# A change to a kernel

A Trainium2 kernel in raw Bass. Each change is traced through the code before it is run; then its result is given, and at the end why.

## The inputs

From the reference program:

~~~python
D_MODEL = 1024
BATCH = 1
SEQ = 256
DEPTH = 2
NSA_HEADS = 8
NSA_GROUPS = 2
NSA_HPG = NSA_HEADS // NSA_GROUPS
NSA_DK = 64
NSA_DV = 64
CMP_BLOCK = 32
CMP_STRIDE = 16
SLC_BLOCK = 64
N_SELECT = 16
WINDOW = 512
MLA_HEADS = 8
MLA_NOPE = 64
MLA_ROPE = 32
MLA_V = 64
MLA_Q_RANK = 384
MLA_KV_RANK = 256
ROPE_THETA = 10000.0
D_FF = 2816
N_MOD = 9
Q_BLOCK = 128
NORM_EPS = 1e-6
IN_SPLITS = (
    NSA_HEADS * NSA_DK,
    NSA_GROUPS * NSA_DK,
    NSA_GROUPS * NSA_DV,
    NSA_GROUPS * NSA_DK,
    NSA_GROUPS * NSA_DV,
    NSA_GROUPS * NSA_DK,
    NSA_GROUPS * NSA_DV,
    3 * NSA_HEADS,
    MLA_Q_RANK,
    MLA_KV_RANK,
    MLA_ROPE,
    2 * D_MODEL,
)
IN_TOTAL = sum(IN_SPLITS)
N_MIXERS = 2
N_A_LAYERS = (DEPTH + 1) // 2
N_B_LAYERS = DEPTH // 2
RMS_EPS = 1e-6
LRU_WIDTH = D_MODEL
LRU_HEADS = 4
LRU_BLOCK = LRU_WIDTH // LRU_HEADS
CONV_WIDTH = 4
LRU_C = 8.0
RWKV_HEAD = 64
RWKV_HEADS = D_MODEL // RWKV_HEAD
DECAY_LORA = 64
AAA_LORA = 64
GATE_LORA = 128
def setup_inputs(seed=0):
    out = dict(first_inputs(seed))
    for name, value in second_inputs(seed + 1).items():
        if name != "x":
            out[name + "_2"] = value
    return out
def setup_inputs(seed=0):
    import zlib
    import numpy as np
    out = dict(_drawn_inputs(seed))
    spreads = {}
    factors = {'cmpk_pe': 3.374,
     'mla_q_norm': 8.0,
     'mla_kv_norm': 5.332,
     'a_conv_b_2': 2.81,
     'a_gate_b_2': 8.0,
     'b_w1_2': 8.0,
     'b_w2_2': 8.0,
     'b_a0_2': 2.907,
     'b_a1_2': 2.999,
     'b_a2_2': 3.08,
     'b_gn_b_2': 33.685,
     'a_b_in_2': 3.126,
     'b_gn_g_2': 2.667}
    for name, (base, spread) in spreads.items():
        noise = np.random.default_rng([zlib.crc32(name.encode()), seed]).standard_normal(out[name].shape)
        drawn = base * np.exp(spread * noise) if base else spread * noise
        out[name] = __import__('jax').numpy.asarray(drawn.astype(out[name].dtype))
    for name, factor in factors.items():
        out[name] = (out[name] * factor).astype(out[name].dtype)
    return out
~~~

## The kernel

This version passes the check below. Parts that the changes do not touch are left out, as marked.

~~~python
import numpy as np
import concourse.bass as bass
from concourse import mybir
from contextlib import ExitStack
F32 = mybir.dt.float32
F32R = mybir.dt.float32r
ALU = mybir.AluOpType
ACT = mybir.ActivationFunctionType
AX = mybir.AxisListType
P = 128
D = 1024
S = 256
KD = D // P
QT = S // P
# ... lines 15 to 23 left out
NCMP = S // CMP_STRIDE - CMP_BLOCK // CMP_STRIDE + 1
NOPE, ROPE = 64, 32
# ... lines 26 to 36 left out
RH, RN = 16, 64
CH = 64
NCH = S // CH
LEVELS = 6
# ... lines 41 to 53 left out
def constant_columns():
    t = np.arange(S)
    c = {}
    c["ident"] = np.eye(P)
# ... lines 58 to 61 left out
    fold[NOPE:] = np.tile(np.eye(ROPE), (2, 2))
    c["fold"] = fold
    inv = np.float32(10000.0) ** (-np.arange(half, dtype=np.float32) / np.float32(half))
    ang = np.arange(S, dtype=np.float32)[None, :] * inv[:, None].astype(np.float32)
# ... lines 66 to 80 left out
    a, b = np.arange(CH)[:, None], np.arange(CH)[None, :]
    two = lambda m: np.concatenate([m, m], 0).reshape(P, -1)
    c["before"], c["upto"], c["eye"] = two(a < b), two(a <= b), two(a == b)
    c["levels"] = two(np.stack([(a >> n + 1 == b >> n + 1) & (a >> n & 1 == 0) & (b >> n & 1 == 1)
                                for n in range(LEVELS)], 1))
    c["within"] = np.tile((t % CH != 0).astype(float), (P, 1))
    c["head_of"] = np.kron(np.eye(2), np.ones((RN, 1)))
    return {k: v.astype(np.float32) for k, v in c.items()}
def packed(parts):
    at, n = {}, 0
    for k, w in parts:
        at[k] = (n, n + w)
        n += w
    return at, n
CONSTS = constant_columns()
ATTN = [k for k in CONSTS if k == "turn" or k.startswith(("causal", "alibi", "cmp"))]
DELTA = ["before", "upto", "eye", "levels", "within"]
# ... lines 98 to 111 left out
    def __init__(self, both):
        self.both = both
    def __getitem__(self, i):
        return self.both[:, i]
    def __iter__(self):
        return iter((self.both[:, 0], self.both[:, 1]))
FILLED = ("square_sums", "rstd", "head_sums", "head_spread", "chunk_used")
SHARED = {"root_part": "root", **{n: "bank_filled" for n in FILLED},
# ... lines 120 to 126 stand in the diff
        self.counts, self.events, self.sems = {}, {}, {}
        self.fixed = False
        self.taken = 0
    def sem(self, name):
        if name not in self.sems:
            self.sems[name] = self.ctx.enter_context(self.nc.semaphore(name))
        return self.sems[name]
    def did(self, name, key, also=(), by=1):
        kind = "bank_filled" if name.endswith("_raw") else SHARED.get(name, name)
        self.counts[kind] = self.counts.get(kind, 0) + by
        for event in ((name, key), *also):
            assert event not in self.events, event
            self.events[event] = (kind, self.counts[kind], self.taken)
        return self.sem(kind), by
    def of(self, name, key):
        if self.seen is None:
            return self.sem("first_writing"), 1
        sem, count, taken = self.seen[(name, key)]
        if (name, key) in self.events:
            taken = self.events[(name, key)][2]
        if not self.fixed:
            self.taken = max(self.taken, taken)
        return self.sem(sem), count
def program(nc, dram, out, seen, stream):
    ctx = ExitStack()
    with ctx:
        led = Ledger(nc, ctx, seen)
        did, of = led.did, led.of
        order = []
        kinds, split_no = [], {}
        def ahead(taken):
            free, taken = taken % 1 > 0, int(taken)
            last, n, cut = None, taken if free else max(taken - 1, 0), 0
            while n < len(kinds):
                if n >= taken and (cut == AHEAD + free or last is not None and n - last >= RING):
                    break
                if last is None:
                    last = n
# ... lines 165 to 189 left out
        stat = sb("stat", [P, 4, QT * RH])
# ... lines 191 to 194 left out
        heap = sb("heap", [P, HEAP])
# ... lines 196 to 224 left out
        key_tok = take(QT * 2 * ROPE).rearrange("p (t c) -> p t c", t=QT)
# ... lines 226 to 229 left out
        bank = ctx.enter_context(nc.psum_tensor("banks", [P, 8, 512], F32))
# ... lines 231 to 260 left out
        def by_head(i, n=1):
            return slots(i, n * KD * S).rearrange("p (q h m t) -> p q h m t", q=QT, h=RH, m=n)
        ar = slots(1, 2 * KD * S).rearrange("p (m k t) -> p m k t", m=2, k=KD)
        bt, kt_, v_t, g_t, bonus = slot[3:8]
        spare = nc.alloc_sbuf_tensor_at("spare", [P, KD * S], F32, offset=free_at)
        by_units = lambda x: x.rearrange("p (q h t) -> p q h t", q=QT, h=RH)
        xn_flat = xn[:, :, :].rearrange("p k t -> p (k t)")
        lab = by_units(xn_flat)
        b_rb, a_qv, pu = by_head(8, 2), by_head(10, 2), by_head(3, 2)
        k_tm, v_tm = by_head(12)[:, :, :, 0, :], by_head(13)[:, :, :, 0, :]
        lak, lrk = by_units(spare[:, :]), by_head(5)[:, :, :, 0, :]
        xit, xi, mi = by_head(1)[:, :, :, 0, :], by_head(3)[:, :, :, 0, :], by_head(4)[:, :, :, 0, :]
        yi = by_units(spare[:, :])
# ... lines 274 to 276 left out
        eh = [slice(0, CH), slice(CH, 2 * CH)]
# ... lines 278 to 282 left out
        xs_t = {j: (slot[3], slot[4])[at] for j, at in XS_AT.items()}
# ... lines 284 to 286 left out
        wide = {n: slots(i, QT * RH * RN) for n, i in (("kk", 5), ("bonus", 11), ("mean", 4), ("var", 5))}
        rkr_t, exp_plus = xn, slot[10]
# ... lines 289 to 291 left out
        def sum_tile(n, what, f):
            if what == SUM_A:
                return (sq if isinstance(n, int) else t_sq)[:, f, :]
            at = min(f, 1) + (f - 1) % 3 * (f > 0)
            if n == 6:
                return latent_n[:, at, :]
            return slot[10][:, (4 if what == SUM_C else 0) + at, :]
# ... lines 299 to 324 left out
        def cols(b, w=S, at=0):
            return bank[:, b, at:at + w]
        ident, ones, eps = const("ident"), const("ones"), const("eps")
# ... lines 328 to 352 left out
        GATE_PARTS = [(0, 2), (KD, KD + 2), (2, KD), (KD + 2, 2 * KD)]
# ... lines 354 to 377 left out
        def _(pe):
            led.taken, led.fixed = 0, True
            readers = {}
            def refill(*banks):
                for b in banks:
                    for event in readers.pop(b, ()):
                        pe.wait_ge(*of(*event))
# ... lines 385 to 394 left out
            def mm3(o, w, j, x, first, last):
                (wh, wl), (xh, xl) = w, x
                ks = slice(j * P, (j + 1) * P)
                mm(o, wl[:, ks], xh, first, False)
                mm(o, wh[:, ks], xl, False, False)
                return mm(o, wh[:, ks], xh, False, last)
            def mm_wide(b, w, j, x, k, first, last):
                (wh, wl), ks = w, slice(j * P, (j + 1) * P)
                mm(bank[:, b, :].rearrange("p (h t) -> p h t", h=2), wh[:, ks], x.both[:, :, k, :], first, False)
                return mm(cols(b), wl[:, ks], x.both[:, 0, k, :], False, last)
# ... lines 405 to 408 left out
            def mm(o, w, r, first, last):
                return nc.tensor.matmul(o, w, r, start=first, stop=last)
            def hold(b, n):
                refill(b)
                for _ in range(n):
                    mm(cols(b, P), ident, ident, True, True)
# ... lines 415 to 428 left out
            def squares_sum(n, k, kn, tts=range(QT)):
# ... lines 430 to 432 left out
                src = sq if isinstance(n, int) else t_sq
# ... lines 434 to 581 left out
            def mix(l, s, norm, next_norm):
# ... lines 583 to 608 left out
                at = 0
# ... lines 610 to 645 left out
                for t in range(QT):
                    pe.wait_ge(*of("key_tok", (l, t)))
# ... lines 648 to 748 left out
                def unit_transpose(u):
# ... lines 750 to 753 left out
                    for j in range(HPG):
                        for k in range(-(-w // P)):
                            n = min(P, w - k * P)
                            c = (j % 2) * S + k * P
                            mn = nc.tensor.transpose(bank[0:n, 4 + j // 2, c:c + P],
                                                     scores_of(u)[:, j, k * P:k * P + n], ident)
                    mn.then_inc(*did("prob_t_raw", (l, u)))
                    readers[4] = readers[5] = [("prob_t", (l, u))]
                def values(i):
                    q, us = PV[i]
                    refill(value_bank(i, 0), value_bank(i, 1))
# ... lines 765 to 790 left out
                def merge(m):
                    b = merge_bank(m)
                    refill(b)
# ... lines 794 to 821 left out
                for c in range(4):
                    for name, x, first in (("w_a", oa_hl, 0), ("w_b", ob_hl, 2)):
                        w, *used = cut(name, l * 4 + c)
                        if c == 0:
                            for i in range(first, first + 2):
# ... lines 827 to 882 left out
            def mem_values(i):
                for e in range(2):
                    bs = [2 * e, 2 * e + 1]
                    refill(*bs)
# ... lines 887 to 898 left out
            def cross(i):
# ... lines 900 to 904 left out
                for q in range(QT):
                    refill(4 + 2 * q, 5 + 2 * q)
# ... lines 907 to 915 left out
                for q in range(QT):
                    refill(4 + 2 * q, 5 + 2 * q)
                    pe.wait_ge(*of("mem_probs", (i, q)))
                    for h in range(MH):
                        for k in range(QT):
                            c = (h % 2) * S + k * P
                            mn = nc.tensor.transpose(bank[:, 4 + 2 * q + h // 2, c:c + P],
                                                     sc2[:, q, h, k * P:(k + 1) * P], ident)
# ... lines 924 to 928 left out
                for q in range(QT):
                    refill(2 * q, 2 * q + 1)
# ... lines 931 to 951 left out
            def head_sums(name, src, ready):
                refill(6)
                for k in range(KD):
                    pe.wait_ge(*of(ready, k))
                    for t in range(QT):
                        mn = mm(bank[:, 6, t * RH + 2 * k:t * RH + 2 * k + 2],
                                src[:, k, t * P:(t + 1) * P], const("head_of"), True, True)
                mn.then_inc(*did("head_sums", name))
                readers[6] = [("head_sums_read", name)]
            def head_spread(name, wait=0, at=0):
# ... lines 962 to 964 left out
                for k in range(KD):
                    b = at + k // 2
                    if k % 2 == 0:
                        refill(b)
                    for t in range(QT):
                        c = t * RH + 2 * k
                        mn = mm(cols(b, P, (k % 2) * S + t * P), wide[name][:, c * RN:(c + 2) * RN], ident,
# ... lines 972 to 975 left out
            def delta_mixer(i):
# ... lines 977 to 1005 left out
                head_sums("kk", kk_sq, "kk_sq")
                lora_up(5, P)
                pe.wait_ge(*of("xs_lower", (0, KD - 1)))
                for f, (name, n, done, readers_of) in enumerate(items(0)):
                    project(name, n, xs_hl[0], done, readers_of)
                    if f == 4:
                        head_spread("kk", at=4)
# ... lines 1013 to 1024 left out
            def delta_core():
                for k in range(KD):
                    pe.wait_ge(*of("rkv", (2, k)))
                for m, src in enumerate((v_t, ar[:, 0], bt, kt_)):
                    for q in range(QT):
                        b = 2 * (q % 2)
                        refill(b, b + 1)
                        for k in range(KD):
                            mn = nc.tensor.transpose(bank[:, b + k // 4, k % 4 * P:(k % 4 + 1) * P],
                                                     src[:, k, q * P:(q + 1) * P], ident)
                        mn.then_inc(*did("tm_raw", (m, q)))
                        readers[b] = readers[b + 1] = [("tm", (m, q))]
                    if m == 0:
                        head_spread("bonus", at=4)
                        pe.wait_ge(*of("ar", 0))
                        pe.wait_ge(*of("k_scaled", KD - 1))
                for n in range(4):
                    q, b = n // 2, 4 * (1 - n % 2)
                    refill(*range(b, b + 4))
                    for j in range(4):
                        k = 4 * (n % 2) + j
                        for m, src in enumerate((bt, kt_)):
                            for e in range(2):
# ... lines 1048 to 1055 stand in the diff
                def in_pairs(b, lhs, rhs, q, done, w=CH):
                    n = 512 // w
                    half = RH // 2
                    for first in range(2):
                        for j in range(half):
                            for e in range(2):
                                h = j + half * (first ^ e)
# ... lines 1063 to 1097 stand in the diff
                    pe.wait_ge(*of("inv_t", (LEVELS - 1, q)))
                    pe.wait_ge(*of("lakv", q))
                    pe.wait_ge(*of("tm", (1, q)))
                    in_pairs(b, xit, lambda e, q, h: a_qv[e, q, h, :, :], q, ("pu_raw", q), P)
                    readers[b] = readers[b + 1] = [("pu_front", q)]
                    readers[b + 2] = readers[b + 3] = [("pu_back", q)]
                def unit(c):
                    return eh[c % 2], c // 2
# ... lines 1106 to 1110 left out
                def gain(cs, bs):
                    refill(*bs)
                    for k in range(KD):
                        for p in range(2):
                            h = 2 * k + p
                            for m in range(2):
                                for c, b in zip(cs, bs):
# ... lines 1118 to 1120 left out
                                    mn = mm(bank[eh[p], b, k * CH:(k + 1) * CH], x, y, m == 0, m == 1)
# ... lines 1122 to 1125 left out
                refill(2, 3, 4, 5)
                for k in range(KD):
                    for p in range(2):
                        h = 2 * k + p
                        for c in (1, 2):
                            e, q = unit(c)
                            mn = mm(bank[eh[p], 2 * c + k // 4, k % 4 * P:(k % 4 + 1) * P], pu[e, q, h, 0, :],
# ... lines 1133 to 1137 left out
                refill(7)
                e, q = unit(3)
                for k in range(KD):
                    for p in range(2):
                        h = 2 * k + p
                        mn = mm(bank[eh[p], 7, k * CH:(k + 1) * CH], pu[e, q, h, 0, :], b_rb[e, q, h, 1, :],
# ... lines 1144 to 1146 left out
                def own(cs, bs):
                    refill(*bs)
                    for k in range(KD):
                        for p in range(2):
                            h = 2 * k + p
                            for m in range(2):
                                for c, b in zip(cs, bs):
# ... lines 1154 to 1156 left out
                                    mn = mm(bank[eh[p], b, k * CH:(k + 1) * CH], x, y, m == 0, m == 1)
# ... lines 1158 to 1160 left out
                def through(c, lhs, rhs, b, done):
                    for first in range(2):
                        for j in range(KD // 2):
                            for p in range(2):
                                k = j + KD // 2 * (first ^ p)
                                mn = mm(bank[eh[p], b + k // 4, j * CH:(j + 1) * CH],
                                        lhs(eh[p], k), rhs(eh[p], k), True, True)
                    mn.then_inc(*did(done, c))
                own((0, 1), (0, 1))
                for c in (1, 2):
                    b = 2 if c == 1 else 4
                    refill(b, b + 1)
# ... lines 1173 to 1178 left out
                for c in range(1, NCH):
                    b = 2 * (c - 1)
                    refill(b, b + 1)
                    pe.wait_ge(*of("y_read", c))
                    pe.wait_ge(*of("state", c))
                    ts = slice(c * CH, (c + 1) * CH)
                    through(c, lambda e, k: state[e, c, k, :], lambda e, k: y_read[e, k, ts], b, "y_state_raw")
# ... lines 1186 to 1197 left out
        def _(dve):
# ... lines 1199 to 1223 left out
            def due(name, key):
                event = of(name, key)
                if not starting[0]:
                    work_ahead(ahead(int(led.taken)))
                return event
# ... lines 1229 to 1232 left out
            def lower(dst, k, src, upper, done, also=()):
                dve.wait_ge(*due(*upper))
                V.tensor_tensor(dst[1][:, k, :], src, dst[0][:, k, :].bitcast(F32), ALU.subtract
# ... lines 1236 to 1650 left out
            def delta_mixer(i):
# ... lines 1652 to 1662 left out
                dve.wait_ge(*due("head_root", "kk"))
                step(V.tensor_scalar(stat[:, 0, :], stat[:, 0, :], 1e-12, None, ALU.max))
                step(V.reciprocal(stat[:, 0, :], stat[:, 0, :]))
                widen("kk", 0)
# ... lines 1667 to 1671 left out
                for b in range(4):
                    dve.wait_ge(*due("head_spread", ("kk", b)))
                    dve.wait_ge(*due("kk", 2 * b + 1))
                    ks, ps = pair(4 + b)
                    ks = slice(2 * b, 2 * b + 2)
                    V.tensor_tensor(kk_t[:, ks, :], kk_t[:, ks, :], ps, ALU.mult).then_inc(
                        *did("head_used", ("kk", b)))
                dve.wait_ge(*due("exp_plus", 0))
# ... lines 1680 to 1686 left out
                dve.wait_ge(*due("kk_a", 3))
                step(V.tensor_tensor(bt, aa_t, kt_, ALU.mult), [("b_scaled", 0)])
                dve.wait_ge(*due("rkv", (2, 2)))
                step(V.tensor_tensor(ar[:, 1], r_t, exp_plus, ALU.mult))
                dve.wait_ge(*due("rkv", (2, 3)))
                dve.wait_ge(*due("exp_before", 0))
                V.scalar_tensor_tensor(ar[:, 0], kk_t, -1.0, sg_t, ALU.mult, ALU.mult).then_inc(*did("ar", 0))
                dve.wait_ge(*due("head_sums", "bonus"))
                step(V.tensor_copy(stat[:, 1, :], bank[:, 6, 0:QT * RH]), [("head_sums_read", "bonus")])
# ... lines 1696 to 1703 left out
                def used(name, m, out_t, src, op):
                    for b in range(4):
                        dve.wait_ge(*due("head_spread", (name, b)))
                        ks, ps = pair(b)
                        V.tensor_tensor(out_t[:, ks, :], src[:, ks, :], ps, op).then_inc(
                            *did("head_used", (name, b)))
                dve.wait_ge(*due("head_sums", "mean"))
                step(V.tensor_scalar(stat[:, 2, :], bank[:, 6, 0:QT * RH], 1.0 / RN, None, ALU.mult),
# ... lines 1712 to 1715 left out
                step(V.tensor_scalar(stat[:, 3, :], bank[:, 6, 0:QT * RH], 1.0 / RN, GN_EPS, ALU.mult, ALU.add),
# ... lines 1717 to 1731 left out
            def delta_core():
                def of_heads(x, n):
                    return x.rearrange("p q (k r) t -> p q r k t", r=2)[:, n // 2, :, 4 * (n % 2):4 * (n % 2) + 4, :]
                def mask(name):
                    return const(name).unsqueeze(1).unsqueeze(1).broadcast_to((P, 2, 4, CH))
                for n in range(4):
                    b = 4 * (1 - n % 2)
                    dve.wait_ge(*due("mats_raw", n))
                    ps = bank[:, b:b + 4, :].rearrange("p (r b) (k m w t) -> p m w r (b k) t", r=2, k=2, m=2, w=2)
                    V.tensor_copy(of_heads(lab, n), ps[:, 0, 0]).then_inc(*did("lab", n))
                    V.tensor_tensor(of_heads(lak, n), ps[:, 1, 0], mask("before"), ALU.mult).then_inc(
                        *did("mats_part", (n, 0)))
                    V.tensor_tensor(of_heads(lrk, n), ps[:, 1, 1], mask("upto"), ALU.mult).then_inc(
                        *did("mats_part", (n, 1)))
                    V.tensor_tensor(of_heads(b_rb[:, :, :, 1, :], n), ps[:, 0, 1], mask("upto"), ALU.mult).then_inc(
                        *did("mats_part", (n, 2), also=[("mats", n)]))
                def unit_banks(b):
# ... lines 1749 to 1767 stand in the diff
                    V.tensor_copy(pu[:, q, 8:16], bank[:, b:b + 2, :].rearrange("p b (h m t) -> p (b h) m t", m=2, t=CH)
                                  ).then_inc(*did("pu_back", q))
                def chunk_bank(b):
                    return bank[:, b, :].rearrange("p (k t) -> p k t", t=CH)
                def decay_of(c):
                    return bcast(w_end[:, :, c], CH)
                dve.wait_ge(*due("gain_raw", (0, 1)))
# ... lines 1775 to 1778 left out
                both = lambda c: bank[:, 2 * c:2 * c + 2, :].rearrange("p b (k m t) -> p m (b k) t", m=2, t=CH)
                eye = bcast_mid(const("eye"), KD)
                V.tensor_tensor(carry[:, 1], both(1)[:, 0], eye, ALU.add).then_inc(*did("carry", 1))
                V.tensor_tensor(carry[:, 2], both(2)[:, 0], eye, ALU.add).then_inc(*did("carry", 2))
                for c in (1, 2):
                    ts = slice(c * CH, (c + 1) * CH)
                    V.tensor_tensor(y_read[:, :, ts], both(c)[:, 1], ar[:, 1, :, ts], ALU.add).then_inc(
# ... lines 1786 to 1788 left out
                for c in (1, 2):
                    b = 2 if c == 1 else 4
                    dve.wait_ge(*due("step_raw", c))
                    ps = bank[:, b:b + 2, 0:S].rearrange("p b (k t) -> p b k t", t=CH)
                    at = lambda x: x.rearrange("p (b k) t -> p b k t", b=2)
                    step(V.tensor_tensor(at(state[:, c + 1]), ps, at(decay_of(c)), ALU.mult), [("step_scaled", c)])
# ... lines 1795 to 1800 left out
                    if c == 1:
                        ts = slice(3 * CH, 4 * CH)
                        dve.wait_ge(*due("y_read_raw", 3))
                        V.tensor_tensor(y_read[:, :, ts], chunk_bank(7), ar[:, 1, :, ts], ALU.add).then_inc(
                            *did("y_read", 3))
                for c in range(1, NCH):
                    b = 2 * (c - 1)
                    ts = slice(c * CH, (c + 1) * CH)
                    dve.wait_ge(*due("y_state_raw", c))
                    dve.wait_ge(*due("own", c))
                    ps = bank[:, b:b + 2, 0:S].rearrange("p b (k t) -> p b k t", t=CH)
                    x = xn[:, :, ts].rearrange("p (b k) t -> p b k t", b=2)
# ... lines 1813 to 1833 left out
        def _(act):
# ... lines 1835 to 1837 left out
            def work_ahead(upto):
                led.fixed = True
                for n in range(worked[0], upto):
                    worked[0] = n + 1
                    if kinds[n] == "cut":
# ... lines 1843 to 1846 left out
                        A.activation(w_hi[:, j % SPLITS, :], ring[:, n % RING, :], ACT.Copy).then_inc(
                            *did("weight_upper", j))
                led.fixed = False
            def due(name, key):
                event = of(name, key)
                if not starting[0]:
                    work_ahead(ahead(led.taken))
                return event
            def upper(dst, k, src, ready, done):
                act.wait_ge(*due(*ready))
                A.activation(dst[0][:, k, :], src, ACT.Copy).then_inc(*did(*done))
            def gain_square(n, f, src, gain):
                if f > 3:
                    act.wait_ge(*due("sum_added", (n, SUM_B, f - 3)))
                A.activation(sum_tile(n, SUM_B, f), src, ACT.Square, scale=gain).then_inc(
# ... lines 1862 to 1886 left out
            def ffn(s):
                for f in range(KF + 2):
                    if f < KF:
# ... lines 1890 to 1893 left out
                        A.activation(gu[:, f % 4], bank[:, b:b + 2, S:2 * S], ACT.Copy).then_inc(
# ... lines 1895 to 1906 left out
            def mix(l, s):
                for i in range(KQ + KKV):
                    act.wait_ge(*due("in_raw", (l, i)))
                    A.activation(latent[:, i, :], cols(held["in_raw", (l, i)]), ACT.Copy).then_inc(*did("latent", (l, i)))
                    A.activation(wk[:, i, :], cols(held["in_raw", (l, i)]), ACT.Square).then_inc(*did("squares", (("m", l), i)))
                for i in range(2, 4):
                    act.wait_ge(*due("in_raw", (l, 5 + i)))
                    A.activation(kv_t[:, i, :], cols(held["in_raw", (l, 5 + i)]), ACT.Copy).then_inc(*did("kv_attn", (l, i)))
                root_of(("m", l), (QRANK, KVRANK))
                for i in range(HPG):
                    act.wait_ge(*due("in_raw", (l, 9 + i)))
                    A.activation(q_t[:, i, :], cols(held["in_raw", (l, 9 + i)]), ACT.Copy, scale=DK ** -0.5).then_inc(
                        *did("q", (l, i)))
                act.wait_ge(*due("tok_raw", (l, 2)))
                for t in range(QT):
                    A.activation(vsw[:, t, :], cols(held["tok_raw", (l, t)], 2 * P), ACT.Copy).then_inc(
# ... lines 1923 to 1925 left out
                    A.activation(key_tok[:, t, 0:ROPE], cols(held["tok_raw", (l, t)], ROPE, 2 * P + 3 * HEADS), ACT.Copy
                                 ).then_inc(*did("key_copied", (l, t)))
                    for e in range(2):
                        A.activation(key_tok[:, t, ROPE + e * HALF:ROPE + (e + 1) * HALF],
                                     cols(held["tok_raw", (l, t)], HALF, 2 * P + 3 * HEADS + (1 - e) * HALF), ACT.Copy
                                     ).then_inc(*did("key_swapped", (l, t, e), also=[("key_tok", (l, t))] if e else []))
                act.wait_ge(*due("key_raw", l))
                A.activation(rope_k[NOPE:P, :], bank[NOPE:P, held["key_raw", l], 0:S], ACT.Copy).then_inc(
                    *did("rope_key", l))
                for j in range(HEADS // 4):
                    act.wait_ge(*due("uk_raw", (l, j)))
                    for e in range(2):
                        A.activation(kh[0:DK, 4 * j + e:4 * j + 4:2, :],
                                     bank[DK * e:DK * e + DK, held["uk_raw", (l, j)], :].rearrange(
                                         "p (h t) -> p h t", h=2), ACT.Copy).then_inc(
# ... lines 1941 to 1944 left out
                def query(p2):
                    act.wait_ge(*(of if p2 < 2 else due)("uq_raw", (l, p2)))
                    A.activation(qh[:, 2 * p2:2 * p2 + 2, :],
                                 bank[:, 4 + p2, :].rearrange("p (h t) -> p h t", h=2), ACT.Copy,
# ... lines 1949 to 1960 left out
                def merge(m):
                    act.wait_ge(*due("merge_raw", (l, m)))
                    A.activation(gm[:, m, :], cols(merge_bank(m)), ACT.Copy).then_inc(*did("merge", (l, m)))
                def back(u):
                    kind, g, q = UNITS[u]
                    n, kk = (NCMP, 1) if kind == "cmp" else (P, q + 1)
# ... lines 1967 to 1969 left out
                    A.activation(probs_of(u)[0:n, :, 0:kk, :],
                                 bank[0:n, 4:6, :].rearrange("p b (j k q) -> p (b j) k q", j=2, k=2)[:, :, 0:kk, :],
                                 ACT.Copy).then_inc(*did("prob_t", (l, u)))
                def out_t(i):
# ... lines 1974 to 1976 left out
                    for g in range(GROUPS):
                        r = slice(DK * g, DK * g + DK)
                        A.activation(o[r, :, q * P:(q + 1) * P],
                                     bank[r, value_bank(i, g), :].rearrange("p (j q) -> p j q", j=HPG), ACT.Copy
                                     ).then_inc(*did("attn_upper", (l, i, g)))
                def merge_gate(part):
                    if part == 0:
                        act.wait_ge(*due("merge", (l, MERGE - 1)))
                    first, end = GATE_PARTS[part]
                    a = gm[:, first:end, :]
# ... lines 1987 to 2040 left out
            def evac(raw, key, dst, done, func=ACT.Copy, ps=None, **more):
# ... lines 2042 to 2093 left out
            def cross(i):
# ... lines 2095 to 2105 left out
                for e in range(2):
                    act.wait_ge(*due("mem_v_raw", (i, e)))
                    b = held["mem_v_raw", (i, e)]
                    A.activation(v2[:, :, e * 512:(e + 1) * 512], bank[:, b:b + 2, :], ACT.Copy).then_inc(
                        *did("mem_v", (i, e)))
                for q in range(QT):
                    act.wait_ge(*due("mem_prob_t_raw", (i, q)))
                    A.activation(pt2[:, q, 0:2, :, :],
                                 bank[:, 4 + 2 * q, :].rearrange("p (j k q) -> p j k q", j=2, k=2),
                                 ACT.Copy).then_inc(*did("mem_prob_t_a", (i, q)))
                for q in range(QT):
                    act.wait_ge(*due("mem_out_raw", (i, q)))
                    A.activation(o2_hl[0][:, :, q * P:(q + 1) * P],
                                 bank[:, 2 * q:2 * q + 2, :].rearrange("p b (f q) -> p (b f) q", f=4),
                                 ACT.Copy).then_inc(*did("mem_out_upper", (i, q)))
                mixed((i, 1), (i, 3), ln(i, 3))
            def mlp(i):
                for j in range(KF2 // 2 + 2):
                    if j < KF2 // 2:
# ... lines 2125 to 2128 left out
                        A.activation(up2[:, j % 4], bank[:, b:b + 2, S:2 * S], ACT.Copy).then_inc(
                            *did("up2_half", (i, j)))
                    if j >= 2:
                        f = 2 * (j - 2)
                        act.wait_ge(*due("hidden2", (i, j - 2)))
                        A.activation(hid2_hl[0][:, f:f + 2, :], up2[:, (j - 2) % 4], ACT.Copy).then_inc(
# ... lines 2135 to 2137 left out
            def delta_mixer(i):
# ... lines 2139 to 2158 left out
                lora(4, RN, ACT.Copy)
# ... lines 2160 to 2162 left out
                for f in range(KD):
# ... lines 2164 to 2166 left out
                    A.activation(k_t[:, f, :], ps, ACT.Copy).then_inc(*did("rkv", (1, f)))
# ... lines 2168 to 2175 left out
                act.wait_ge(*due("head_sums", "kk"))
                A.activation(stat[:, 0, :], bank[:, 6, 0:QT * RH], ACT.Sqrt).then_inc(
                    *did("head_root", "kk", also=[("head_sums_read", "kk")]))
# ... lines 2179 to 2184 left out
                for f in range(KD):
                    if f == 0:
                        act.wait_ge(*due("decay_sum", KD - 1))
                        A.activation(kt_, xn[:, :, :], ACT.Exp, scale=E_HALF).then_inc(*did("exp_minus", 0))
                        A.activation(exp_plus, xn[:, :, :], ACT.Exp, scale=-E_HALF).then_inc(*did("exp_plus", 0))
                    elif f == 2:
                        act.wait_ge(*due("before_sum", KD - 1))
                        A.activation(sg_t, sg_t, ACT.Exp, scale=-E_HALF)
                        act.wait_ge(*due("exp_plus", 0))
                        A.activation(w_end[:, :, :], exp_plus.rearrange("p k (c t) -> p k c t", t=CH)[:, :, :, CH - 1],
                                     ACT.Copy).then_inc(*did("exp_before", 0))
# ... lines 2196 to 2207 left out
            def delta_core():
                for m, dst in enumerate((v_tm, a_qv[:, :, :, 0, :], b_rb[:, :, :, 0, :], k_tm)):
                    for q in range(QT):
                        b = 2 * (q % 2)
                        act.wait_ge(*due("tm_raw", (m, q)))
                        A.activation(dst[:, q], bank[:, b:b + 2, :].rearrange("p b (h t) -> p (b h) t", t=CH),
                                     ACT.Copy).then_inc(*did("tm", (m, q)))
                def unit_banks(b):
# ... lines 2216 to 2226 stand in the diff
                    A.activation(pu[:, q, 0:8], bank[:, b:b + 2, :].rearrange("p b (h m t) -> p (b h) m t", m=2, t=CH),
                                 ACT.Copy).then_inc(*did("pu_front", q))
                for cs, bs in (((0, 1), (0, 1)), ((2, 3), (6, 7))):
                    act.wait_ge(*due("own_raw", cs))
                    for c, b in zip(cs, bs):
                        A.activation(xn[:, :, c * CH:(c + 1) * CH],
                                     bank[:, b, :].rearrange("p (k t) -> p k t", t=CH), ACT.Copy).then_inc(
                            *did("own", c))
# ... lines 2235 to 2266 left out
        def _(pool):
# ... lines 2268 to 2315 left out
            for i in range(DEPTH):
                if i == 1:
# ... lines 2318 to 2321 left out
                    for k in range(KD):
                        pool.wait_ge(*of("rkv", (1, k)))
                        G.tensor_tensor(kk_t[:, k, :], k_t[:, k, :], vec("k_k", k).broadcast_to((P, S)), ALU.mult).then_inc(
                            *did("kk", k))
                    for k in range(KD):
# ... lines 2327 to 2329 left out
                        pool.wait_ge(*of("kk", k))
                        pool.wait_ge(*of("k_gain", k))
                        G.tensor_tensor(k_t[:, k, :], k_t[:, k, :], k_gain[:, k, :], ALU.mult).then_inc(
                            *did("k_mixed", k))
                    for b in range(4):
                        pool.wait_ge(*of("head_used", ("kk", b)))
                        ks = slice(2 * b, 2 * b + 2)
                        G.tensor_tensor(aa_t[:, ks, :], kk_t[:, ks, :], aa_t[:, ks, :], ALU.mult).then_inc(
                            *did("kk_a", b))
                    pool.wait_ge(*of("b_scaled", 0))
# ... lines 2340 to 2352 stand in the diff
                sums((i, 1))
                added((i, 1))
                sums((i, 2))
                for q in range(QT):
                    pool.wait_ge(*of("mem_rden", (i, q)))
                    G.tensor_tensor(sc2[:, q], sc2[:, q], bcast(den[:, q, :], S), ALU.mult).then_inc(
                        *did("mem_probs", (i, q)))
                sums((i, 3))
# ... lines 2361 to 2451 left out
~~~

## The check

Each version is built for the chip and then run in the instruction-level simulator with its race detector on. The run must end, and the outputs must be finite and agree with the reference within bounds. A version can fail by a data race, a semaphore race, a deadlock, NaN or inf, wrong values, a read of memory that it has not written, or a refusal by the build. The simulator fills memory that was never written with NaN and refuses most reads of bytes that still belong to an earlier tile. The race detector takes semaphore waits and drains, with what follows from them, as order. Queue order serves between TensorE's matmuls and transposes, except in the row-tile case below; on another engine it does not order a compute instruction's write after an earlier compute instruction's read, whatever the distance. It also counts as data races, when nothing orders them, two engines on one PSUM bank and 32-partition quadrant, reads included; two matmuls from different row tiles of one tiling mode into one bank and quadrant; and two Pool instructions in which different Q7 cores both read or both write the same 16 partitions, the cores being counted from each operand's start partition. A wait on an engine's compute instruction covers its earlier compute instructions. Most reads of SBUF or PSUM bytes last written under another tensor's name are refused, padding included.

## Change 1, to the kernel above

~~~diff
--- before.py
+++ after.py
@@ -120,7 +120,17 @@
           **{n: "half_copied" for n in ("gate_up_half", "up2_half", "mixed_half")},
           **{n: "halves_added" for n in ("gate_up", "up2", "mixed")},
           "xs_part": "xs_upper", "mu_rest": "gain_product", "k_gain": "lora_out", "k_mixed": "kk",
-          "kk_a": "kk", "key_copied": "key_tok", "key_swapped": "key_tok", "exp_before": "exp_plus"}
+          "kk_a": "kk", "key_copied": "key_tok", "key_swapped": "key_tok", "exp_before": "exp_plus", "inv_t_copied": "y_inv"}
+def turn_of(n):
+    return 0 if n % 2 else 4
+def y_bank(n, q):
+    return turn_of(n) ^ (0 if q == 0 else 4 if n == 1 else 6)
+def t_bank(n, q):
+    return turn_of(n) ^ (4 if q else 2)
+def i_bank(n, q):
+    return turn_of(n) ^ (4 * (n == LEVELS - 1) + 2 * q)
+def inv_t_done(n, q):
+    return ("inv_t_copied" if q == 0 and n else "inv_t"), (n, q)
 class Ledger:
     def __init__(self, nc, ctx, seen):
         self.nc, self.ctx, self.seen = nc, ctx, seen
@@ -1048,8 +1058,14 @@
                                 ts = slice(q * P + e * CH, q * P + (e + 1) * CH)
                                 for p in range(2):
                                     at = j % 2 * S + m * P
-                                    mn = mm(bank[eh[e], b + 2 * p + j // 2, at:at + P], src[eh[p], k, ts],
-                                            ar[eh[p], :, k, ts], True, True)
+                                    b2 = b + 2 * p + j // 2
+                                    if m == 0 and p == 1:
+                                        for w in range(2):
+                                            mn = mm(bank[eh[e ^ 1 ^ w], b2, at + w * CH:at + (w + 1) * CH],
+                                                    src[eh[p], k, ts], ar[eh[p], w, k, ts], True, True)
+                                    else:
+                                        mn = mm(bank[eh[e], b2, at:at + P], src[eh[p], k, ts],
+                                                ar[eh[p], :, k, ts], True, True)
                     mn.then_inc(*did("mats_raw", n))
                     for bb in range(b, b + 4):
                         readers[bb] = [("mats", n)]
@@ -1063,35 +1079,65 @@
                                 mn = mm(bank[eh[e], b + h // n, h % n * w:(h % n + 1) * w],
                                         lhs[eh[e], q, h, :], rhs(eh[e], q, h), True, True)
                     mn.then_inc(*did(*done))
+                def in_quads(outs, last):
+                    for first in range(2):
+                        for j in range(RH // 4):
+                            for f in range(2):
+                                for e in range(2):
+                                    h = 2 * j + f + RH // 2 * (first ^ e)
+                                    for b, flip, lhs, rhs in outs:
+                                        mn = mm(bank[eh[e ^ (f & flip)], b + h // 8, h % 8 * CH:(h % 8 + 1) * CH],
+                                                lhs(eh[e], h), rhs(eh[e], h), True, True)
+                    mn.then_inc(*did(*last))
+                lakv_bank = 0, 6
+                xi_bank, xit_bank = (4, 2), (6, 4)
                 for q in range(QT):
-                    b = 4 + 2 * q
+                    b, bt2 = xi_bank[q], xit_bank[q]
+                    refill(b, b + 1, bt2, bt2 + 1)
+                    pe.wait_ge(*of("level", (0, q)))
+                    in_quads([(b, 0, lambda e, h: mi[e, q, h, :], lambda e, h: ident[e, e]),
+                              (bt2, 1, lambda e, h: ident[e, e], lambda e, h: mi[e, q, h, :])], ("y_raw", (0, q)))
+                    readers[b] = readers[b + 1] = [("inv", (0, q))]
+                    readers[bt2] = readers[bt2 + 1] = [("inv_t", (0, q))]
+                    b = lakv_bank[q]
                     refill(b, b + 1)
                     pe.wait_ge(*of("mats", 2 * q + 1))
                     pe.wait_ge(*of("tm", (0, q)))
                     in_pairs(b, lak, lambda e, q, h: v_tm[e, q, h, :], q, ("lakv_raw", q))
                     readers[b] = readers[b + 1] = [("lakv", q)]
-                for n in range(LEVELS):
+                def first_product(n, q):
+                    b = y_bank(n, q)
+                    refill(b, b + 1)
+                    pe.wait_ge(*of("level", (n, q)))
+                    pe.wait_ge(*of("inv", (n - 1, q)))
+                    in_quads([(b, 1, lambda e, h: mi[e, q, h, :], lambda e, h: xi[e, q, h, :])], ("y_raw", (n, q)))
+                    readers[b] = readers[b + 1] = [("y_inv", (n, q))]
+                def turned_over(n, q):
+                    b = t_bank(n, q)
+                    refill(b, b + 1)
+                    pe.wait_ge(*of("inv", (n - 1, q)))
+                    in_quads([(b, 1, lambda e, h: xi[e, q, h, :], lambda e, h: ident[e, e])],
+                             ("inv_t_raw", (n - 1, q)))
+                    readers[b] = readers[b + 1] = [inv_t_done(n - 1, q)]
+                for n in range(1, LEVELS):
+                    first_product(n, 0)
+                    if n > 1:
+                        turned_over(n, 0)
+                        turned_over(n, 1)
+                    first_product(n, 1)
                     for q in range(QT):
-                        b = 2 * q
+                        b = i_bank(n, q)
                         refill(b, b + 1)
-                        pe.wait_ge(*of("level", (n, q)))
-                        if n:
-                            pe.wait_ge(*of("inv", (n - 1, q)))
-                            in_pairs(b, mi, lambda e, q, h: xi[e, q, h, :], q, ("y_raw", (n, q)))
-                            readers[b] = readers[b + 1] = [("y_inv", (n, q))]
+                        pe.wait_ge(*of("y_inv", (n, q)))
+                        pe.wait_ge(*of(*inv_t_done(n - 1, q)))
+                        if n < LEVELS - 1:
+                            in_quads([(b, 1, lambda e, h: xit[e, q, h, :], lambda e, h: yi[e, q, h, :])],
+                                     ("inv_raw", (n, q)))
+                            readers[b] = readers[b + 1] = [("inv", (n, q))]
                         else:
-                            in_pairs(b, mi, lambda e, q, h: ident[e, e], q, ("y_raw", (n, q)))
-                            readers[b] = readers[b + 1] = [("inv", (n, q))]
-                    for q in range(QT if n else 0):
-                        pe.wait_ge(*of("y_inv", (n, q)))
-                        pe.wait_ge(*of("inv_t", (n - 1, q)))
-                        if n < LEVELS - 1:
-                            refill(4, 5)
-                            in_pairs(4, xit, lambda e, q, h: yi[e, q, h, :], q, ("inv_raw", (n, q)))
-                            readers[4] = readers[5] = [("inv", (n, q))]
-                        refill(6, 7)
-                        in_pairs(6, yi, lambda e, q, h: xit[e, q, h, :], q, ("inv_t_raw", (n, q)))
-                        readers[6] = readers[7] = [("inv_t", (n, q))]
+                            in_quads([(b, 0, lambda e, h: yi[e, q, h, :], lambda e, h: xit[e, q, h, :])],
+                                     ("inv_t_raw", (n, q)))
+                            readers[b] = readers[b + 1] = [("inv_t", (n, q))]
                 for q in range(QT):
                     b = 4 * q
                     refill(*range(b, b + 4))
@@ -1749,19 +1795,22 @@
                     return bank[:, b:b + 2, :].rearrange("p b (h t) -> p (b h) t", t=CH)
                 eye = bcast_mid(const("eye"), RH)
                 for q in range(QT):
-                    dve.wait_ge(*due("level", (0, q)))
-                    V.tensor_tensor(xit[:, q], mi[:, q], eye, ALU.add).then_inc(*did("inv_t", (0, q)))
                     dve.wait_ge(*due("y_raw", (0, q)))
-                    V.tensor_tensor(xi[:, q], unit_banks(2 * q), eye, ALU.add).then_inc(*did("inv", (0, q)))
+                    V.tensor_tensor(xi[:, q], unit_banks(4 - 2 * q), eye, ALU.add).then_inc(*did("inv", (0, q)))
+                    V.tensor_tensor(xit[:, q], unit_banks(6 - 2 * q), eye, ALU.add).then_inc(*did("inv_t", (0, q)))
                 for n in range(1, LEVELS):
+                    if n > 1:
+                        dve.wait_ge(*due("inv_t_raw", (n - 1, 1)))
+                        V.tensor_copy(xit[:, 1], unit_banks(t_bank(n, 1))).then_inc(*did("inv_t", (n - 1, 1)))
                     for q in range(QT):
                         if n < LEVELS - 1:
                             dve.wait_ge(*due("inv_raw", (n, q)))
-                            V.tensor_tensor(xi[:, q], unit_banks(4), xi[:, q], ALU.add).then_inc(
+                            V.tensor_tensor(xi[:, q], unit_banks(i_bank(n, q)), xi[:, q], ALU.add).then_inc(
                                 *did("inv", (n, q)))
-                        dve.wait_ge(*due("inv_t_raw", (n, q)))
-                        V.tensor_tensor(xit[:, q], unit_banks(6), xit[:, q], ALU.add).then_inc(
-                            *did("inv_t", (n, q)))
+                        else:
+                            dve.wait_ge(*due("inv_t_raw", (n, q)))
+                            V.tensor_tensor(xit[:, q], unit_banks(i_bank(n, q)), xit[:, q], ALU.add).then_inc(
+                                *did("inv_t", (n, q)))
                 for q in range(QT):
                     b = 4 * q + 2
                     dve.wait_ge(*due("pu_raw", q))
@@ -2216,11 +2265,15 @@
                     return bank[:, b:b + 2, :].rearrange("p b (h t) -> p (b h) t", t=CH)
                 for q in range(QT):
                     act.wait_ge(*due("lakv_raw", q))
-                    A.activation(a_qv[:, q, :, 1, :], unit_banks(4 + 2 * q), ACT.Copy).then_inc(*did("lakv", q))
+                    A.activation(a_qv[:, q, :, 1, :], unit_banks(6 * q), ACT.Copy).then_inc(*did("lakv", q))
                 for n in range(1, LEVELS):
                     for q in range(QT):
                         act.wait_ge(*due("y_raw", (n, q)))
-                        A.activation(yi[:, q], unit_banks(2 * q), ACT.Copy).then_inc(*did("y_inv", (n, q)))
+                        A.activation(yi[:, q], unit_banks(y_bank(n, q)), ACT.Copy).then_inc(*did("y_inv", (n, q)))
+                        if n > 1 and q == 0:
+                            act.wait_ge(*due("inv_t_raw", (n - 1, 0)))
+                            A.activation(xit[:, 0], unit_banks(t_bank(n, 0)), ACT.Copy).then_inc(
+                                *did("inv_t_copied", (n - 1, 0)))
                 for q in range(QT):
                     b = 4 * q
                     act.wait_ge(*due("pu_raw", q))
@@ -2340,13 +2393,12 @@
                     for k in range(KD):
                         G.tensor_tensor(kt_[:, k, :], kt_[:, k, :], k_t[:, k, :], ALU.mult).then_inc(
                             *did("k_scaled", k))
-                    for n in range(4):
-                        pool.wait_ge(*of("lab", n))
                     for n in range(LEVELS):
                         for q in range(QT):
                             if n:
                                 pool.wait_ge(*of("y_raw", (n - 1, q)))
-                                pool.wait_ge(*of("inv_t", (0, q)))
+                            else:
+                                pool.wait_ge(*of("lab", 2 * q + 1))
                             lv = const("levels")[:, n * CH:(n + 1) * CH]
                             G.tensor_tensor(mi[:, q], lab[:, q], bcast_mid(lv, RH), ALU.mult).then_inc(
                                 *did("level", (n, q)))
~~~

### Trace

1. The hunks in diff order.
- Header: `inv_t_copied` joins the `y_inv` semaphore; new `y_bank`, `t_bank`, `i_bank` and `inv_t_done`.
- PE mats: for `m == 0 and p == 1` the 128-column product is split into two of 64, the first into the other partition half.
- PE inverse: `in_quads` replaces `in_pairs`; level 0 makes `xi` and `xit` on PE; lakv moves to banks 0 and 6; levels 1..5 transpose `xi` on PE.
- DVE: `xit` now comes from PSUM; the copy of `xit[:, 1]` is new.
- ACT: lakv bank `6 * q`; new copy of `xit[:, 0]`.
- Pool: the four `lab` waits become `lab 2*q+1` at level 0; the `inv_t` wait goes.

2. Bank arithmetic. `y_bank`: n=1 gives 0, 4; n=2 gives 4, 2; n=3 gives 0, 6; n=5 gives 0, 6. `t_bank`: n=2 gives 6, 0; n=3 gives 2, 4; n=5 gives 2, 4. `i_bank`: n=1 gives 0, 2; n=2 gives 4, 6; n=5 gives 4, 6. Consumers: DVE reads `4 - 2 * q` (4, 2) and `6 - 2 * q` (6, 4), matching `xi_bank` and `xit_bank`; ACT reads `6 * q` (0, 6), matching `lakv_bank`. Each write is preceded by `refill` of both banks. At n=2, `first_product(2, 0)` takes bank 4, whose reader is `y_inv (1, 1)`; `turned_over(2, 1)` takes bank 0, whose reader is `inv (1, 0)`. The bank map agrees on both sides.

3. Does the half swap keep values right? For odd h, mats puts the lab block in half `e ^ 1`, while w=1 lands in half e, so `b_rb` is unmoved. `mi` is thus swapped for odd h. At level 0 `xi` (flip 0) stays swapped and `xit` (flip 1) goes to the true half. `first_product` multiplies swapped `mi` and `xi` and flips, so `yi` is true. The inverse product takes true `xit` and `yi` and flips, so `xi` is swapped again. `turned_over` flips back to true. The last level's inverse product has flip 0 and gives true `xit`, as the pu product needs. The layout is consistent.

4. Could the waits cycle? PE at level 1 issues y(1,0) after `inv (0, 0)` and y(1,1) after `inv (0, 1)`; DVE produces those after y_raw(0, q). At n=2, ACT does y_inv(2,0), then `inv_t_copied (1, 0)`, then y_inv(2,1). PE issues first_product(2,0), turned_over(2,0), turned_over(2,1), first_product(2,1). DVE first waits `inv_t_raw (1, 1)`, issued before PE needs `inv_t (1, 1)`. No cycle appears.

5. Row tiles inside `in_quads`. Operands on `eh[e]` have K=64, so e is the row tile. The output is `bank[eh[e ^ (f & flip)], b + h // 8, ...]` with `h = 2 * j + f + 8 * (first ^ e)`, so the bank is `b + (first ^ e)`. For flip=1:
- first=0, j=0, f=0: e=0 writes bank b, half 0; e=1 writes bank b+1, half 1.
- first=0, j=0, f=1: e=0 writes bank b, half 1; e=1 writes bank b+1, half 0.
- first=0, j=3, f=1 (last): e=0 writes h=7, bank b, half 1; e=1 writes h=15, bank b+1, half 0.
- first=1, j=0, f=0: e=0 writes h=8, bank b+1, half 0; e=1 writes h=0, bank b, half 1.
So does any bank half receive both row tiles? Bank b+1, partitions 0..63, gets row tile 1 with h=15 and then, in the very next matmul, row tile 0 with h=8. Both touch quadrants 0 and 1. There is no semaphore between them: the loop has only `mn =` and one `then_inc` at the end.

6. Does queue order close it? The Trainium skill's PSUM page says different row tiles may not access one bank at the same time, that software must synchronize them, and that two TensorE writes from different row tiles of one tiling mode into one bank and quadrant raise the collision error. The check also exempts row tiles from TensorE queue order. The columns differ, but the rule goes by bank and quadrant. The removed `in_pairs` wrote `bank[eh[e], ...]`, so at its turn row tile 0 entered half 0 of a bank that row tile 1 had written only in half 1. The flip removes that separation. In the level-0 call the `xi` output has flip 0 and is safe; the interleaved `xit` output has flip 1 and meets it. It recurs in every `first_product`, `turned_over` and non-final inverse product. This stands as a fault.

7. Mats with the same question: the split writes go to `b + 2 * p + j // 2`, and row tile p=0 uses banks b, b+1 while p=1 uses b+2, b+3. One row tile per bank, so the new half swap is harmless there.

8. Pool gate. `mi` is `by_head(4)` and `kt_` is `slot[4]` (from `bt, kt_, v_t, g_t, bonus = slot[3:8]`). The definitions of `slot` and `slots` are left out; the matching indices, as with `slots(1, ...)` for `ar` before `slot[3]`, indicate the same bytes. `mi[:, 0]` is the first 16*64 = 1024 floats of 2048, which is `kt_` k=0..3. Old code waited for lab 0..3, hence mats_raw 3 and every read of `kt_`. New code writes `mi[:, 0]` after lab 1, which follows mats_raw 1 only. Mats n=2 has q=1 and k=0..3 and reads `kt_[eh[p], k, ts]`, tokens 128..255, in those bytes. PE starts n=2 after `mats 0`, and nothing makes Pool wait for mats_raw 2. This is a second unordered pair, Pool write against PE read, and it comes earlier in the run.

9. Level 0 for q=1 waits lab 3, which covers mats_raw 3, so `mi[:, 1]` is safe. Later levels wait `y_raw (n - 1, q)`, which covers PE reads of `mi` and, at level 0, both products. `xit` overlays `ar[:, 0]`, but is written after y_raw(0, q), behind all mats on PE. Both close.

10. Shared semaphore `y_inv`: both event names are incremented by ACT alone, in program order, so the counts are met in one order.

11. Weighing. The values are algebraically sound, and no deadlock or illegal operand appears. Two unordered accesses remain: the early `mi` write over `kt_`, resting on left-out slot definitions, and the row-tile change into one bank half in `in_quads`, shown wholly by printed lines. Both are of the same class, and neither needs a particular data value. The forecast is that the race detector reports one of them before any output is compared.

Verdict before the run: it fails with a data race (chance of passing: 6 in 100).

### Result

The version failed with a data race.

~~~text
RaceCondition: Single-core race (core 0)
WRITE(heap) without proper synchronization with prior op READ(heap) which is PE instruction #10661, but this WRITE is only synchronized with PE instructions through #10654.
Prior Instruction I-14147 :  PE Matmult out=[dt.float32@banks_set+2176:[[4096, 64], [1, 128]]] in=[dt.float32@heap_set+2176:[[28672, 64], [2048, 2], [1, 64]], dt.float32@heap_set+8320:[[28672, 64], [1, 64]]] start_tensor_calc=True stop_tensor_calc=True tile_size=(64, 64) tile_position=(0, 0) 
Current Instruction I-27048 :  PL TensorTensor wait:S[lab]>=2 out=[dt.float32@heap_set+8192:[[28672, 128], [1, 1024]]] in=[dt.float32@xn_t_set:[[2048, 128], [1, 1024]], dt.float32@delta_consts_50_set+192:[[832, 128], [0, 16], [1, 64]]] op=AluOpType.mult  update:S[level]++1
~~~

## Trying a fix

Step 8 holds: `S[lab]>=2` stops at PE #10654; #10661, six matmuls into mats 2, reads `kt_` at 8320 inside the write from 8192. The first half needs lab 2. Steps 5 and 6 leave row tiles unordered in `in_quads`; a wait between its passes supplies that order.

~~~diff
--- before.py
+++ after.py
@@ -116,5 +116,5 @@
     def __iter__(self):
         return iter((self.both[:, 0], self.both[:, 1]))
-FILLED = ("square_sums", "rstd", "head_sums", "head_spread", "chunk_used")
+FILLED = ("square_sums", "rstd", "head_sums", "head_spread", "chunk_used", "quads_half")
 SHARED = {"root_part": "root", **{n: "bank_filled" for n in FILLED},
           **{n: "half_copied" for n in ("gate_up_half", "up2_half", "mixed_half")},
@@ -1082,4 +1082,7 @@
                 def in_quads(outs, last):
                     for first in range(2):
+                        if first:
+                            mn.then_inc(*did("quads_half", last))
+                            pe.wait_ge(*of("quads_half", last))
                         for j in range(RH // 4):
                             for f in range(2):
@@ -2399,5 +2402,5 @@
                                 pool.wait_ge(*of("y_raw", (n - 1, q)))
                             else:
-                                pool.wait_ge(*of("lab", 2 * q + 1))
+                                pool.wait_ge(*of("lab", 2 + q))
                             lv = const("levels")[:, n * CH:(n + 1) * CH]
                             G.tensor_tensor(mi[:, q], lab[:, q], bcast_mid(lv, RH), ALU.mult).then_inc(
~~~

Lab 2 follows mats 2, the last reader of `kt_` k=0..3; lab 3 still guards the other half. In `in_quads` the row tiles exchange banks only after a completed pass. The new increments join `bank_filled`, which PE alone raises, so its counts stay in one order and no semaphore is added. PE waits only on matmuls already issued, so no cycle arises. The remaining risk is a fault in left-out code or in the new bank rotation. Chance of passing: 80 in 100.

The patched version passed the check.

The run confirms both waits together; neither was tested alone, and the patched version was not run on a chip. `lab 2` cures the Pool fault and leaves `mi[:, 0]` free of mats n=3; `mats_raw 2` would serve too beside the old wait for `lab 1`, which the read of `lab[:, 0]` needs. The wait between the passes of `in_quads` is not needed in the last level's inverse products, where flip is 0. That PE alone raises `bank_filled` rests partly on left-out lines.

## Why change 1 failed

The rule is the check's: a write needs a wait that covers earlier reads by another engine. The removed Pool loop over all four `lab` events gave that order before the change, since DVE writes `lab 3` only after waiting for `mats_raw 3`. The Trainium skill's overview page calls unsynchronised access to one memory a real hazard, so a chip could read overwritten `kt_` values (not run).

The trace in hindsight. Step 8 decided it. Its guess that `mi` and `kt_` share bytes rested on left-out slot definitions, and the message's heap offsets bear it out.

One detail of step 5 is false for the level-0 call: "in the very next matmul" holds with one output, but there the `xi` product for h=8 stands between the two `xit` products. Bank and half are still as stated.

Two wordings are loose. Step 1 says that levels 1..5 transpose `xi` on PE, but `turned_over` runs only for n=2..5 and transposes the `xi` of levels 1..4. Step 6 calls `in_pairs` removed, but the lakv and pu products still use it.

The second fault of steps 5 and 6 rests on the printed lines and the check's rule on row tiles. No message names it, because the first run stopped at the Pool write. The patched version orders the two passes, so its pass does not show what the check reports without that wait. Step 11 left open which fault would be reported.

To carry over. When a wait on several events is narrowed to those that guard an instruction's input, list every engine that still reads or writes the output's bytes, under whatever name, and find the order that covers its last access.
